# A change to a kernel

A Trainium2 kernel in raw Bass. Each change is traced through the code before it is run; then its result is given, and at the end why.

## The inputs

From the reference program:

~~~python
D_MODEL = 1024
BATCH = 1
SEQ = 1024
DEPTH = 1
N_MIXERS = 3
CHUNK = 64
Q_BLOCK = 128
RMS_EPS = 1e-6
LN_EPS = 1e-5
CONV_WIDTH = D_MODEL
CONV_K = 31
FOX_HEAD_DIM = 64
FOX_HEADS = D_MODEL // FOX_HEAD_DIM
FOX_WIDTH = FOX_HEADS * FOX_HEAD_DIM
SSM_WIDTH = D_MODEL
SSM_GROUP = 16
SSM_GROUPS = SSM_WIDTH // SSM_GROUP
SSM_STATE = 64
DT_MIN = 1e-3
DT_MAX = 1e-1
N_CONV_LAYERS = len(range(0, DEPTH, N_MIXERS))
N_FOX_LAYERS = len(range(1, DEPTH, N_MIXERS))
N_SSM_LAYERS = len(range(2, DEPTH, N_MIXERS))
kernel_name = "interleaved_conv_fox_s5_trunk"
~~~

The reference program's inputs, by name, type and shape:

~~~text
x: float32 [1, 1024, 1024]
norm_g: float32 [1, 1024]
a_w_in: float32 [1, 1024, 3072]
a_conv_w: float32 [1, 31, 1024]
a_conv_b: float32 [1, 1024]
a_ln_g: float32 [1, 1024]
a_ln_b: float32 [1, 1024]
a_w_out: float32 [1, 1024, 1024]
b_w_in: float32 [0, 1024, 4112]
b_f_bias: float32 [0, 16]
b_q_norm: float32 [0, 64]
b_k_norm: float32 [0, 64]
b_w_out: float32 [0, 1024, 1024]
c_w_in: float32 [0, 1024, 2048]
c_log_dt: float32 [0, 64]
c_a_re: float32 [0, 64, 64]
c_a_im: float32 [0, 64, 64]
c_b_re: float32 [0, 64, 64, 16]
c_b_im: float32 [0, 64, 64, 16]
c_c_re: float32 [0, 64, 16, 64]
c_c_im: float32 [0, 64, 16, 64]
c_d: float32 [0, 1024]
c_w_glu: float32 [0, 1024, 1024]
c_b_glu: float32 [0, 1024]
c_w_out: float32 [0, 1024, 1024]
~~~

## The kernel

This version passes the check below. Lines that stand in the diff are not repeated here, as marked.

~~~python
from contextlib import ExitStack
import concourse.bass as bass
from concourse import mybir
F32 = mybir.dt.float32
F32R = mybir.dt.float32r
ALU = mybir.AluOpType
ACT = mybir.ActivationFunctionType
P = 128
HALF = 512
RMS_EPS = 1e-6
# ... lines 11 to 20 stand in the diff
    TAPS = per_channel.shape[1] // KC - 4
    PAD = TAPS - 1
    NH = T // HALF
    TPH = HALF // P
    UNITS = [m for kind, j in STAGES for m in ([("b", j), ("a", j)] if kind == "ab" else [("g", j)])]
# ... lines 26 to 66 stand in the diff
        def sb(name, shape, dt=F32, into=ctx):
            return into.enter_context(nc.sbuf_tensor(name, shape, dt))
        def sem(name):
            return ctx.enter_context(nc.semaphore(name))
        nat = sb("nat", [P, NT, D])
        x_hi = sb("x_hi", [P, KC, T], F32R)
        x_lo = sb("x_lo", [P, KC, T], F32R)
        sgate = sb("sgate", [P, KC, T])
        raw = sb("raw", [P, 2, KC * P])
        chan = sb("chan", [P, KC * (TAPS + 4)])
        ident = sb("ident", [P, P])
        sumsq = sb("sumsq", [P, NT])
        rms = sb("rms", [P, NT])
        half_neg = sb("half_neg", [P, NT])
        stats = sb("stats", [P, NT, KC // 2, 6])
        mean_var = sb("mean_var", [P, NT, 2])
        var_eps = sb("var_eps", [P, NT])
        rstd = sb("rstd", [P, NT])
        shift = sb("shift", [P, NT])
# ... lines 86 to 103 stand in the diff
        consts_in = sem("consts_in")
        x_in = [sem(f"x_in{t}") for t in range(NT)]
        raw_in = [sem(f"raw_in{i}") for i in range(2)]
        sumsq_ready = [sem(f"sumsq_ready{t}") for t in range(NT)]
        exponent_ready = sem("exponent_ready")
        pads_ready = sem("pads_ready")
        ms_ready = sem("ms_ready")
        rms_ready = sem("rms_ready")
        xs_ready = [sem(f"xs_ready{t}") for t in range(NT)]
        xt_ready = sem("xt_ready")
        xhi_ready = sem("xhi_ready")
        xlo_ready = sem("xlo_ready")
        whi_ready = sem("whi_ready")
        wlo_ready = sem("wlo_ready")
        unit_ready = {k: sem(f"{k}_ready") for k in "abg"}
        bank_free = [sem(f"bank_free{i}") for i in range(4)]
        x1_free = sem("x1_free")
        sig_ready = sem("sig_ready")
        u_ready = sem("u_ready")
        sgate_ready = sem("sgate_ready")
        steps_done = sem("steps_done")
        prod_ready = sem("prod_ready")
        sums_done = sem("sums_done")
        ct_ready = sem("ct_ready")
        ct_copied = sem("ct_copied")
        stats_ready = sem("stats_ready")
        mv_ready = sem("mv_ready")
        veps_ready = sem("veps_ready")
        rstd_ready = sem("rstd_ready")
        shift_ready = sem("shift_ready")
        norm_dve = sem("norm_dve")
        norm_act = sem("norm_act")
        nt_ready = sem("nt_ready")
        actv_ready = sem("actv_ready")
        v_ready = sem("v_ready")
        vhi_ready = sem("vhi_ready")
        vlo_ready = sem("vlo_ready")
        y_ready = sem("y_ready")
        y_added = sem("y_added")
        y_out = sem("y_out")
        JOBS = [("x", 0, k) for k in range(KC)]
# ... lines 145 to 176 stand in the diff
        @block.sync
        def _(sp):
            for t in range(NT):
                if t == 5:
                    sp.dma_start(raw[:, 0, :], w_in[PART[UNITS[0][0]], UNITS[0][1]]).then_inc(raw_in[0], 16)
                sp.dma_start(nat[:, t, :], x[t * P:(t + 1) * P, :]).then_inc(x_in[t], 16)
            for m in range(1, NU):
                kind, j = UNITS[m]
                if m >= 2:
                    sp.wait_ge(wlo_ready, m - 1)
                sp.dma_start(raw[:, m % 2, :], w_in[PART[kind], j]).then_inc(raw_in[m % 2], 16)
            for r in range(NWO):
                m = NU + r
# ... lines 190 to 200 stand in the diff
            sp.wait_ge(y_out, 16 * NH * NT)
        @block.tensor
        def _(pe):
            def transpose_x(h, k):
                wait_bank(pe, ("x", h, k))
                for i in range(TPH):
                    t = TPH * h + i
                    pe.wait_ge(xs_ready[t], 1)
                    ins = nc.tensor.transpose(bank(("x", h, k))[:, i * P:(i + 1) * P],
                                              nat[:, t, k * P:(k + 1) * P], ident[:])
                ins.then_inc(xt_ready, 1)
            def project(m, h):
                kind, _ = UNITS[m]
                pe.wait_ge(wlo_ready, m + 1)
                wait_bank(pe, ("unit", m, h))
                for k in range(KC):
                    if m == 0:
                        pe.wait_ge(xlo_ready, KC * h + k + 1)
                    for i, (w, xx) in enumerate(terms(w_hi, w_lo, x_hi, x_lo)):
                        ins = nc.tensor.matmul(bank(("unit", m, h)), w[:, m % 3, k, :],
                                               xx[:, k, h * HALF:(h + 1) * HALF],
                                               start=(k == 0 and i == 0), stop=(k == KC - 1 and i == 2))
# ... lines 223 to 234 stand in the diff
                                              src[:, t * P:(t + 1) * P], ident[:])
# ... lines 236 to 251 stand in the diff
            for k in range(KC):
                transpose_x(0, k)
            for k in range(KC // 2):
                transpose_x(1, k)
            project(0, 0)
            for k in range(KC // 2, KC):
                transpose_x(1, k)
            project(1, 0)
            for m in range(2):
                project(m, 1)
# ... lines 262 to 294 stand in the diff
            act.dma_start(chan[:], per_channel).then_inc(consts_in, 16)
            act.dma_start(ident[:], identity).then_inc(consts_in, 16)
            def square(t):
                act.wait_ge(x_in[t], 16)
                nc.scalar.activation(sgate[:, t, :], nat[:, t, :], ACT.Square,
                                     accum_out=sumsq[:, t:t + 1]).then_inc(sumsq_ready[t], 1)
            def split_x(h, k):
                act.wait_ge(xt_ready, KC * h + k + 1)
                nc.scalar.activation(x_hi[:, k, h * HALF:(h + 1) * HALF], bank(("x", h, k)), ACT.Copy,
                                     scale=norm_g[:, k:k + 1]).then_inc(xhi_ready, 1)
            def split_w(m):
                act.wait_ge(raw_in[m % 2], 16 * (m // 2 + 1))
                if m >= 3:
                    count_used(m - 3)
                nc.scalar.activation(w_hi[:, m % 3, :, :].rearrange("p k n -> p (k n)"), raw[:, m % 2, :],
                                     ACT.Copy).then_inc(whi_ready, 1)
            def count_used(m):
                kind, _ = UNITS[m]
                act.wait_ge(unit_ready[kind], NH * nth(kind, m))
            def read_unit(m, h):
                kind, j = UNITS[m]
                act.wait_ge(unit_ready[kind], NH * (nth(kind, m) - 1) + h + 1)
                if kind == "b":
                    if j >= 1:
                        act.wait_ge(u_ready, NH * (j - 1) + h + 1)
                    nc.scalar.activation(sig[:, h, :], bank(("unit", m, h)), ACT.Sigmoid).then_inc(sig_ready, 1)
                    act.wait_ge(sig_ready, NH * j + h + 1)
                    act.sem_inc(free(("unit", m, h)), 1)
                else:
# ... lines 324 to 344 stand in the diff
            split_w(0)
            for k in range(KC):
                split_x(0, k)
                if k in (1, 4):
                    square(6 + k // 4)
            split_w(1)
            for k in range(KC):
                if k == 4:
                    read_unit(0, 0)
                split_x(1, k)
            made = 0
# ... lines 356 to 364 stand in the diff
                    product(made)
                    made += 1
                if UNITS[m][0] != "a" and m > 0:
                    read_unit(m, 0)
                while made < quota:
                    product(made)
# ... lines 371 to 417 stand in the diff
            nc.vector.memset(u[:, :, 0:PAD], 0.0).then_inc(pads_ready, 1)
            dve.wait_ge(pads_ready, 1)
            def square(t):
                dve.wait_ge(x_in[t], 16)
                nc.vector.tensor_tensor_reduce(out=sgate[:, t, :], in0=nat[:, t, :], in1=nat[:, t, :], scale=1.0,
                                               scalar=0.0, op0=ALU.mult, op1=ALU.add,
                                               accum_out=sumsq[:, t:t + 1]).then_inc(sumsq_ready[t], 1)
            def scale_x(t):
                dve.wait_ge(rms_ready, t + 1)
                nc.vector.tensor_scalar(nat[:, t, :], nat[:, t, :], rms[:, t:t + 1], None,
                                        ALU.mult).then_inc(xs_ready[t], 1)
            def split_x(h, k):
                dve.wait_ge(xhi_ready, KC * h + k + 1)
                part = slice(h * HALF, (h + 1) * HALF)
                nc.vector.scalar_tensor_tensor(x_lo[:, k, part], bank(("x", h, k)), norm_g[:, k:k + 1],
                                               x_hi[:, k, part].bitcast(F32), ALU.mult,
                                               ALU.subtract).then_inc(xlo_ready, 1)
                dve.wait_ge(xlo_ready, KC * h + k + 1)
                dve.sem_inc(free(("x", h, k)), 1)
            def split_w(m):
                dve.wait_ge(whi_ready, m + 1)
                nc.vector.tensor_tensor(w_lo[:, m % 3, :, :].rearrange("p k n -> p (k n)"), raw[:, m % 2, :],
                                        w_hi[:, m % 3, :, :].rearrange("p k n -> p (k n)").bitcast(F32),
                                        ALU.subtract).then_inc(wlo_ready, 1)
            def conv_in(m, h):
                _, j = UNITS[m]
# ... lines 444 to 500 stand in the diff
            square(3)
            scale_x(2)
            scale_x(3)
            square(5)
            for k in range(KC):
                split_x(0, k)
                if k == 3:
                    split_w(0)
                    scale_x(4)
            split_w(1)
            for k in range(KC):
                split_x(1, k)
            conv_in(1, 0)
            total = len(STEPS)
            done = 0
            for m in range(NU):
                if m + 2 < NU:
                    split_w(m + 2)
                quota = steps_by[m]
                middle = (done + quota) // 2
                if m > 0 and UNITS[m - 1][0] == "a":
                    if done < quota and UNITS.index(("a", STEPS[done][0])) < m - 1:
                        step(done)
                        done += 1
                    conv_in(m - 1, 1)
                while done < middle:
                    step(done)
                    done += 1
                if UNITS[m][0] == "a" and m > 1:
                    conv_in(m, 0)
                while done < quota:
                    step(done)
# ... lines 533 to 579 stand in the diff
                pool.wait_ge(sumsq_ready[t], 1)
                nc.gpsimd.tensor_scalar(sumsq[:, part], sumsq[:, part], 1.0 / D, RMS_EPS, ALU.mult,
                                        ALU.add).then_inc(ms_ready, 1)
                pool.wait_ge(ms_ready, t + 1)
                nc.gpsimd.tensor_tensor(rms[:, part], sumsq[:, part], half_neg[:, part],
                                        ALU.pow).then_inc(rms_ready, 1)
                if t > 4:
# ... lines 587 to 614 stand in the diff
    from concourse.bass_utils import run_bass_kernel_spmd
    def arr(name):
        return np.asarray(inputs[name])
    x = arr("x")[0]
    T, D = x.shape
    KC = D // P
    w_in, w_out = arr("a_w_in")[0], arr("a_w_out")[0]
    conv_w = arr("a_conv_w")[0]
    w_in = w_in.reshape(KC, P, 3, KC, P).transpose(2, 3, 1, 0, 4).reshape(3, KC, P, KC * P)
    w_out = w_out.reshape(KC // 2, 2, P, D // HALF, HALF).transpose(3, 0, 2, 1, 4)
    def by_channel(v):
        return v.reshape(KC, P).T
    per_channel = np.concatenate(
        [conv_w.reshape(-1, KC, P).transpose(2, 1, 0).reshape(P, -1)]
        + [by_channel(arr(n)[0]) for n in ("a_conv_b", "a_ln_g", "a_ln_b", "norm_g")], axis=1)
    arrays = {k: np.ascontiguousarray(v) for k, v in {
        "x": x, "w_in": w_in, "w_out": w_out, "per_channel": per_channel,
        "identity": np.eye(P, dtype=np.float32)}.items()}
    nc = bacc.Bacc("TRN2", target_bir_lowering=False, num_devices=1)
    aps = [nc.dram_tensor(k, v.shape, F32, kind="ExternalInput").ap() for k, v in arrays.items()]
    out = nc.dram_tensor("y", [T, D], F32, kind="ExternalOutput").ap()
    gated_conv_layer(nc, *aps, out)
    r = run_bass_kernel_spmd(nc, [arrays], core_ids=[0])
    return r.results[0]["y"].reshape(1, T, D)
~~~

## The check

Each version is built for the chip and then run in the instruction-level simulator with its race detector on. The run must end, and the outputs must be finite and agree with the reference within bounds. A version can fail by a data race, a semaphore race, a deadlock, NaN or inf, wrong values, a read of memory that it has not written, or a refusal by the build. The simulator fills memory that was never written with NaN and refuses most reads of bytes that still belong to an earlier tile. The race detector takes semaphore waits and drains, with what follows from them, as order. Queue order serves between TensorE's matmuls and transposes, except in the row-tile case below; on another engine it does not order a compute instruction's write after an earlier compute instruction's read, whatever the distance. It also counts as data races, when nothing orders them, two engines on one PSUM bank and 32-partition quadrant, reads included; two matmuls from different row tiles of one tiling mode into one bank and quadrant; and two Pool instructions in which different Q7 cores both read or both write the same 16 partitions, the cores being counted from each operand's start partition. A wait on an engine's compute instruction covers its earlier compute instructions. Most reads of SBUF or PSUM bytes last written under another tensor's name are refused, padding included.

## Change 1, to the kernel above

~~~diff
--- before.py
+++ after.py
@@ -11,10 +11,14 @@
 LN_EPS = 1e-5
 STAGES = [("ab", 0), ("ab", 1), ("ab", 2), ("ab", 3), ("ab", 4), ("g", 0), ("ab", 5), ("g", 1),
           ("ab", 6), ("g", 2), ("ab", 7), ("g", 3), ("g", 4), ("g", 5), ("g", 6), ("g", 7)]
-POOL_PARTS = [(0, 9), (1, 31), (3, 31), (6, 31)]
-VECTOR_TILES = [0, 2, 4, 5, 7]
-PRODUCTS_A_UNIT = 4.4
-UNIT_US, SPLIT_US, CONV_IN_US, STEP_US = 10.45, 1.2, 0.75, 1.205
+GPSIMD_PARTS = [(0, (0, 1), range(0, 9)), (1, (0, 1), range(0, 31)), (3, (0, 1), range(0, 31)),
+                (6, (0,), range(0, 31)), (6, (1,), range(0, 31))]
+VECTOR_PARTS = [(0, (0,), range(9, 31)), (0, (1,), range(9, 31)), (2, (0, 1), range(0, 31)),
+                (4, (0, 1), range(0, 31)), (5, (0, 1), range(0, 31)), (7, (0,), range(0, 31)),
+                (7, (1,), range(0, 31))]
+LATE = [(6, 1), (7, 1)]
+UNIT_US, SPLIT_US, CONV_IN_US, STEP_US, SUM_US = 10.45, 1.2, 0.75, (0.68, 1.205), (1.25, 2.38)
+STREAM_STEPS, STREAM_PRODUCTS = 3, 3
 def gated_conv_layer(nc, x, w_in, w_out, per_channel, identity, out):
     T, D = x.shape
     NT, KC = T // P, D // P
@@ -26,41 +30,56 @@
     NU = len(UNITS)
     PART = {"a": 0, "b": 1, "g": 2}
     AHEAD = 2
-    POOL_TAPS = dict(POOL_PARTS)
-    STEPS = []
-    for j in VECTOR_TILES:
-        own_taps = range(POOL_TAPS.get(j, 0), TAPS)
-        STEPS += [(j, k) for k in own_taps] + [(j, "join")] + [(j, "pool")] * (j in POOL_TAPS)
-    STEP_END = {j: max(n for n, (i, _) in enumerate(STEPS) if i == j) + 1 for j in VECTOR_TILES}
-    PRODUCTS = [(j, k) for j, count in POOL_PARTS for k in range(count)]
-    PRODUCT_END = {j: max(n for n, (i, _) in enumerate(PRODUCTS) if i == j) + 1 for j, _ in POOL_PARTS}
-    SUM_END = {j: PRODUCT_END[j] - i - 1 for i, (j, _) in enumerate(POOL_PARTS)}
-    def by_unit(work, room):
+    STEPS = [(j, halves, k) for j, halves, taps in VECTOR_PARTS for k in [*taps, "join"]]
+    LATER = [n for n, (j, _, _) in enumerate(STEPS) if j == VECTOR_PARTS[2][0]][12]
+    STEPS.insert(LATER, (0, (0, 1), "gpsimd"))
+    FIRST_TAP = {(j, h): taps[0] for j, halves, taps in VECTOR_PARTS for h in halves}
+    STEP_END = {(j, h): n + 1 for n, (j, halves, _) in enumerate(STEPS) for h in halves}
+    VECTOR_TILES = sorted({j for j, _, _ in VECTOR_PARTS}, key=lambda j: STEP_END[j, 0])
+    GPSIMD_TILES = sorted({j for j, _, _ in GPSIMD_PARTS})
+    PRODUCTS = [(j, halves, k) for j, halves, taps in GPSIMD_PARTS for k in taps]
+    PRODUCT_END = {(j, h): n + 1 for n, (j, halves, _) in enumerate(PRODUCTS) for h in halves}
+    SUM_OF, SUM_END = [], {}
+    for i, (j, halves, taps) in enumerate(GPSIMD_PARTS):
+        base = len(SUM_OF) - i
+        SUM_OF += [base + max(k, 1) for k in taps]
+        SUM_END.update({(j, h): SUM_OF[-1] for h in halves})
+    def by_unit(work, room, cost):
         counts, n, rest = [], 0, 0.0
         for m in range(NU):
             rest += room(m)
-            while rest >= 1 and n < len(work) and UNITS.index(("a", work[n][0])) < m:
-                n, rest = n + 1, rest - 1
+            while n < len(work):
+                j, halves, _ = work[n]
+                us = cost[len(halves) - 1]
+                early = j == 0 and halves == (0,)
+                if rest < us or not (early or UNITS.index(("a", j)) < m):
+                    break
+                n, rest = n + 1, rest - us
             rest = min(rest, 1.0)
             counts.append(n)
         return counts
     def step_room(m):
-        us = UNIT_US - SPLIT_US * (m + 2 < NU)
-        us -= CONV_IN_US * ((UNITS[m][0] == "a") + (m > 0 and UNITS[m - 1][0] == "a"))
-        return us / STEP_US
-    steps_by = by_unit(STEPS, step_room)
-    products_by = by_unit(PRODUCTS, lambda m: PRODUCTS_A_UNIT)
+        us = UNIT_US if m > 1 else UNIT_US / 2
+        us -= SPLIT_US * (m + 2 < NU)
+        return us - CONV_IN_US * ((UNITS[m][0] == "a") + (m > 0 and UNITS[m - 1][0] == "a"))
+    steps_by = by_unit(STEPS, step_room, STEP_US)
+    products_by = by_unit(PRODUCTS, lambda m: UNIT_US, SUM_US)
     TRANSPOSE_AFTER = {}
     for j in range(KC):
-        m = 0
-        while m < NU - 1 and ((j in STEP_END and steps_by[m] < STEP_END[j])
-                              or (j not in STEP_END and products_by[max(m - 1, 0)] < PRODUCT_END[j])):
-            m += 1
-        TRANSPOSE_AFTER.setdefault(m, []).append(j)
-    AFTER = {j: m for m, tiles in TRANSPOSE_AFTER.items() for j in tiles}
+        for h in range(NH):
+            if (j, h) in LATE:
+                continue
+            m = 0
+            while m < NU - 1 and (((j, h) in STEP_END and steps_by[m] < STEP_END[j, h])
+                                  or ((j, h) not in STEP_END
+                                      and products_by[max(m - 1, 0)] < PRODUCT_END[j, h])):
+                m += 1
+            TRANSPOSE_AFTER.setdefault(m, []).append((j, h))
+    AFTER = {jh: m for m, tiles in TRANSPOSE_AFTER.items() for jh in tiles}
     STATS_AFTER = {}
-    for g in range(KC // 2):
-        STATS_AFTER.setdefault(min(NU, max(AFTER[2 * g], AFTER[2 * g + 1]) + 1), []).append(g)
+    for g in range(KC // 2 - 1):
+        last = max(AFTER[j, h] for j in (2 * g, 2 * g + 1) for h in range(NH))
+        STATS_AFTER.setdefault(min(NU, last + 1), []).append(g)
     NWO = NH * KC // 2
     ctx = ExitStack()
     with ctx:
@@ -86,18 +105,16 @@
         conv_w = chan[:, 0:KC * TAPS].rearrange("p (j k) -> p j k", k=TAPS)
         conv_b, ln_g, ln_b, norm_g = (
             chan[:, KC * (TAPS + i):KC * (TAPS + i + 1)] for i in range(4))
+        sig = sb("sig", [P, 2, HALF])
         first = ExitStack()
         with first:
             w_hi = sb("w_hi", [P, 3, KC, P], F32R, first)
             w_lo = sb("w_lo", [P, 3, KC, P], F32R, first)
             u = sb("u", [P, 4, PAD + T], F32, first)
-            sig = sb("sig", [P, NH, HALF], F32, first)
             dconv = sb("dconv", [P, T], F32, first)
             pconv = sb("pconv", [P, 2, T], F32, first)
             prod = sb("prod", [P, 3, T], F32, first)
-        wo_hi = sb("wo_hi", [P, KC, D], F32R)
-        wo_lo = sb("wo_lo", [P, KC, D], F32R)
-        act_v = sb("act_v", [P, NH, HALF])
+        wo = [(sb(f"wo_hi{n}", [P, KC, HALF], F32R), sb(f"wo_lo{n}", [P, KC, HALF], F32R)) for n in range(D // HALF)]
         acc = ctx.enter_context(nc.psum_tensor("acc", [P, 4, HALF], F32))
         mm = ctx.enter_context(nc.psum_tensor("mm", [P, 4, HALF], F32))
         acc2 = [acc[:, 0:2, :].rearrange("p a b -> p (a b)"), acc[:, 2:4, :].rearrange("p a b -> p (a b)")]
@@ -145,32 +162,47 @@
         JOBS += [("unit", 0, 0), ("unit", 1, 0), ("unit", 0, 1), ("unit", 1, 1)]
         for m in range(2, NU):
             JOBS += [("unit", m, 0), ("unit", m, 1)]
-            JOBS += [("conv", j, h) for j in TRANSPOSE_AFTER.get(m, []) for h in range(NH)]
-        JOBS += [("norm", k, h) for k in range(KC) for h in range(NH)]
-        NUMBER = {job: n for n, job in enumerate(JOBS)}
-        CONV_ORDER = [j for kind, j, h in JOBS if kind == "conv" and h == 0]
+            JOBS += [("conv", *jh) for jh in TRANSPOSE_AFTER.get(m, [])]
+        ROUND4 = len(JOBS)
+        JOBS += [("norm", k, 0) for k in range(KC)] + [("conv", *jh) for jh in LATE]
+        JOBS += [("norm", k, 1) for k in range(KC)]
+        BANK, USES = {}, [0] * 4
+        USE = {}
+        for n, job in enumerate(JOBS):
+            BANK[job] = n % 4 if n < ROUND4 else (n - ROUND4) % 2
+            USE[job] = USES[BANK[job]]
+            USES[BANK[job]] += 1
+        CONV_JOBS = [(j, h) for kind, j, h in JOBS if kind == "conv"]
+        CT = {jh: n + 1 for n, jh in enumerate(CONV_JOBS)}
+        OUTPUTS = [(t, n) for h in range(NH) for n in range(D // HALF) for t in range(TPH * h, TPH * (h + 1))]
+        A, M = "acc", "mm"
+        OUT_BANK = [(A, 0), (A, 2), (M, 2), (M, 3), (A, 1), (A, 3), (A, 0), (A, 2),
+                    (M, 2), (M, 3), (M, 0), (M, 1), (A, 1), (A, 3), (A, 0), (A, 2)]
+        def out_bank(q):
+            which, b = OUT_BANK[q]
+            return (acc if which == A else mm)[:, b, :]
         def bank(job):
             if job[:2] == ("x", 1):
                 return acc[:, job[2] % 4, :]
-            return mm[:, NUMBER[job] % 4, :]
+            return mm[:, BANK[job], :]
         def free(job):
             if job[:2] == ("x", 1):
                 return x1_free
-            return bank_free[NUMBER[job] % 4]
+            return bank_free[BANK[job]]
         def wait_bank(pe, job):
             if job[:2] == ("x", 1):
                 if job[2] >= 4:
                     pe.wait_ge(x1_free, job[2] - 3)
-                return
-            n = NUMBER[job]
-            if n >= 4:
-                pe.wait_ge(bank_free[n % 4], n // 4)
+            elif USE[job]:
+                pe.wait_ge(bank_free[BANK[job]], USE[job])
         def nth(kind, m):
             return sum(k == kind for k, _ in UNITS[:m + 1])
-        def pool_slot(j):
-            return [i for i, _ in POOL_PARTS].index(j) % 2
-        def u_in(j, k):
-            return u[:, j % 4, k:k + T]
+        def gpsimd_slot(j):
+            return GPSIMD_TILES.index(j) % 2
+        def columns(halves):
+            return slice(HALF * halves[0], HALF * (halves[-1] + 1))
+        def u_in(j, halves, k):
+            return u[:, j % 4, k + HALF * halves[0]:k + HALF * (halves[-1] + 1)]
         def terms(hi1, lo1, hi2, lo2):
             return ((hi1, hi2), (hi1, lo2), (lo1, hi2))
         block = ctx.enter_context(nc.Block())
@@ -190,11 +222,10 @@
                 sp.wait_ge(wlo_ready, m - 1)
                 sp.dma_start(raw[:, m % 2, :].rearrange("p (k n) -> p k n", k=2),
                              w_out[r // (KC // 2), r % (KC // 2)]).then_inc(raw_in[m % 2], 16)
-            sp.wait_ge(nt_ready, KC * NH)
             for t in range(NT):
+                sp.wait_ge(nt_ready, KC * (t // TPH + 1))
                 sp.dma_start(nat[:, t, :], x[t * P:(t + 1) * P, :]).then_inc(x_in[t], 16)
-            for q in range(NH * NT):
-                n, t = divmod(q, NT)
+            for q, (t, n) in enumerate(OUTPUTS):
                 sp.wait_ge(y_added, q + 1)
                 sp.dma_start(out[t * P:(t + 1) * P, n * HALF:(n + 1) * HALF],
                              nat[:, t, n * HALF:(n + 1) * HALF]).then_inc(y_out, 16)
@@ -223,12 +254,12 @@
                 ins.then_inc(unit_ready[kind], 1)
             def transpose_conv(j, h):
                 wait_bank(pe, ("conv", j, h))
-                if j in STEP_END:
-                    pe.wait_ge(steps_done, STEP_END[j])
+                if (j, h) in STEP_END:
+                    pe.wait_ge(steps_done, STEP_END[j, h])
                     src = dconv[:, :]
                 else:
-                    pe.wait_ge(sums_done, SUM_END[j])
-                    src = pconv[:, pool_slot(j), :]
+                    pe.wait_ge(sums_done, SUM_END[j, h])
+                    src = pconv[:, gpsimd_slot(j), :]
                 for i in range(TPH):
                     t = TPH * h + i
                     ins = nc.tensor.transpose(bank(("conv", j, h))[:, i * P:(i + 1) * P],
@@ -236,16 +267,16 @@
                 ins.then_inc(ct_ready, 1)
             def transpose_norm(k, h):
                 wait_bank(pe, ("norm", k, h))
-                pe.wait_ge(norm_dve, NT // 2)
-                pe.wait_ge(norm_act, NT // 2)
+                pe.wait_ge(norm_dve, TPH // 2 * (h + 1))
+                pe.wait_ge(norm_act, TPH // 2 * (h + 1))
                 for i in range(TPH):
                     t = TPH * h + i
                     ins = nc.tensor.transpose(bank(("norm", k, h))[:, i * P:(i + 1) * P],
                                               nat[:, t, k * P:(k + 1) * P], ident[:])
                 ins.then_inc(nt_ready, 1)
             def out_product(dst, t, n, k):
-                for i, (v, w) in enumerate(terms(x_hi, x_lo, wo_hi, wo_lo)):
-                    ins = nc.tensor.matmul(dst, v[:, k, t * P:(t + 1) * P], w[:, k, n * HALF:(n + 1) * HALF],
+                for i, (v, w) in enumerate(terms(x_hi, x_lo, *wo[n])):
+                    ins = nc.tensor.matmul(dst, v[:, k, t * P:(t + 1) * P], w[:, k, :],
                                            start=(k == 0 and i == 0), stop=(k == KC - 1 and i == 2))
                 return ins
             pe.wait_ge(consts_in, 32)
@@ -262,33 +293,39 @@
             for m in range(2, NU):
                 project(m, 0)
                 project(m, 1)
-                for j in TRANSPOSE_AFTER.get(m, []):
-                    for h in range(NH):
-                        transpose_conv(j, h)
+                for j, h in TRANSPOSE_AFTER.get(m, []):
+                    transpose_conv(j, h)
+            pe.wait_ge(steps_done, STEP_END[7, 0])
+            for b in (2, 3):
+                pe.wait_ge(bank_free[b], USES[b])
             for k in range(KC + AHEAD):
                 if k < KC:
-                    for h in range(NH):
-                        transpose_norm(k, h)
+                    transpose_norm(k, 0)
                 if k >= AHEAD:
                     pe.wait_ge(vlo_ready, k - AHEAD + 1)
                     pe.wait_ge(wlo_ready, NU + (k - AHEAD) // 2 + 1)
-                    for t in range(4):
-                        ins = out_product(acc[:, t, :], t, 0, k - AHEAD)
+                    for q in range(TPH):
+                        ins = out_product(out_bank(q), *OUTPUTS[q], k - AHEAD)
                         if k == KC + AHEAD - 1:
                             ins.then_inc(y_ready, 1)
-            for q in range(4, NH * NT):
-                n, t = divmod(q, NT)
-                if q == NT:
-                    pe.wait_ge(wlo_ready, NU + NWO)
-                if q < 8:
-                    last = ("norm", KC - 1, 0)
-                    uses = sum(i % 4 == q % 4 for i in range(len(JOBS)))
-                    pe.wait_ge(bank_free[q % 4], uses)
+            for j, h in LATE:
+                transpose_conv(j, h)
+            pe.wait_ge(wlo_ready, NU + NWO)
+            for q in range(TPH, NH * NT):
+                if OUT_BANK[q] in OUT_BANK[:q]:
+                    before = max(i for i in range(q) if OUT_BANK[i] == OUT_BANK[q])
+                    pe.wait_ge(y_added, before + 1)
+                elif OUT_BANK[q][0] == M:
+                    b = OUT_BANK[q][1]
+                    pe.wait_ge(bank_free[b], USES[b])
                 else:
-                    pe.wait_ge(y_added, q - 7)
-                dst = (acc if q % 8 < 4 else mm)[:, q % 4, :]
+                    pe.wait_ge(steps_done, len(STEPS))
                 for k in range(KC):
-                    ins = out_product(dst, t, n, k)
+                    if q == 2 * TPH:
+                        pe.wait_ge(vlo_ready, KC + k + 1)
+                    ins = out_product(out_bank(q), *OUTPUTS[q], k)
+                    if q in (6, 7) and k % 2:
+                        transpose_norm(4 * (q - 6) + k // 2, 1)
                 ins.then_inc(y_ready, 1)
         @block.scalar
         def _(act):
@@ -324,21 +361,20 @@
                     nc.scalar.activation(sgate[:, j, h * HALF:(h + 1) * HALF], bank(("unit", m, h)),
                                          ACT.Silu).then_inc(free(("unit", m, h)), 1)
             def product(n):
-                j, k = PRODUCTS[n]
+                j, halves, k = PRODUCTS[n]
                 if k == 0:
                     act.wait_ge(u_ready, NH * (j + 1))
                 if n >= 3:
-                    j0, k0 = PRODUCTS[n - 3]
-                    act.wait_ge(sums_done, SUM_END[j0] - (POOL_TAPS[j0] - 1) + max(k0, 1))
-                nc.scalar.activation(prod[:, n % 3, :], u_in(j, k), ACT.Identity, scale=conv_w[:, j, k:k + 1],
+                    act.wait_ge(sums_done, SUM_OF[n - 3])
+                nc.scalar.activation(prod[:, n % 3, 0:HALF * len(halves)], u_in(j, halves, k), ACT.Identity,
+                                     scale=conv_w[:, j, k:k + 1],
                                      bias=conv_b[:, j:j + 1] if k == 0 else 0.0).then_inc(prod_ready, 1)
             def copy_conv(j, h):
-                i = NH * CONV_ORDER.index(j) + h
-                act.wait_ge(ct_ready, i + 1)
+                act.wait_ge(ct_ready, CT[j, h])
                 nc.scalar.activation(nat[:, TPH * h:TPH * (h + 1), j * P:(j + 1) * P],
                                      bank(("conv", j, h)).rearrange("p (t c) -> p t c", c=P),
                                      ACT.Copy).then_inc(ct_copied, 1)
-                act.wait_ge(ct_copied, i + 1)
+                act.wait_ge(ct_copied, CT[j, h])
                 act.sem_inc(free(("conv", j, h)), 1)
             for t in (0, 2, 4):
                 square(t)
@@ -356,9 +392,8 @@
             for m in range(NU):
                 if m + 2 < NU:
                     split_w(m + 2)
-                for j in TRANSPOSE_AFTER.get(m - 1, []):
-                    for h in range(NH):
-                        copy_conv(j, h)
+                for j, h in TRANSPOSE_AFTER.get(m - 1, []):
+                    copy_conv(j, h)
                 quota = products_by[m]
                 middle = (made + quota) // 2
                 while made < middle:
@@ -371,47 +406,69 @@
                     made += 1
                 if UNITS[m][0] != "a":
                     read_unit(m, 1)
-            while made < len(PRODUCTS):
+            while made < PRODUCT_END[6, 0]:
                 product(made)
                 made += 1
-            for j in TRANSPOSE_AFTER[NU - 1]:
-                for h in range(NH):
-                    copy_conv(j, h)
+            for j, h in TRANSPOSE_AFTER[NU - 1]:
+                copy_conv(j, h)
             def split_wo(r):
                 m = NU + r
                 n, kp = divmod(r, KC // 2)
                 act.wait_ge(raw_in[m % 2], 16 * (m // 2 + 1))
-                nc.scalar.activation(wo_hi[:, 2 * kp:2 * kp + 2, n * HALF:(n + 1) * HALF],
+                nc.scalar.activation(wo[n][0][:, 2 * kp:2 * kp + 2, :],
                                      raw[:, m % 2, :].rearrange("p (k n) -> p k n", k=2),
                                      ACT.Copy).then_inc(whi_ready, 1)
+            def normalise(h):
+                act.wait_ge(shift_ready, h + 1)
+                for t in range(TPH * h + TPH // 2, TPH * (h + 1)):
+                    nc.scalar.activation(nat[:, t, :], nat[:, t, :], ACT.Identity, scale=rstd[:, t:t + 1],
+                                         bias=shift[:, t:t + 1]).then_inc(norm_act, 1)
+            def act_norm(k, h):
+                n = KC * h + k
+                act.wait_ge(nt_ready, n + 1)
+                if n >= 2:
+                    act.wait_ge(v_ready, n - 1)
+                nc.scalar.activation(sig[:, n % 2, :], bank(("norm", k, h)), ACT.Silu, scale=ln_g[:, k:k + 1],
+                                     bias=ln_b[:, k:k + 1]).then_inc(actv_ready, 1)
+                act.wait_ge(actv_ready, n + 1)
+                act.sem_inc(free(("norm", k, h)), 1)
+            def split_v(k, h):
+                act.wait_ge(v_ready, KC * h + k + 1)
+                part = slice(HALF * h, HALF * (h + 1))
+                nc.scalar.activation(x_hi[:, k, part], sgate[:, k, part], ACT.Copy).then_inc(vhi_ready, 1)
             count_used(NU - 1)
-            act.wait_ge(prod_ready, len(PRODUCTS))
-            act.wait_ge(steps_done, len(STEPS))
-            act.wait_ge(ct_ready, NH * KC)
+            act.wait_ge(prod_ready, PRODUCT_END[1, 1])
+            act.wait_ge(steps_done, STEP_END[5, 1])
             act.wait_ge(u_ready, NH * KC)
-            for r in range(2):
-                split_wo(r)
-            act.wait_ge(shift_ready, 1)
-            for t in range(NT // 2, NT):
-                nc.scalar.activation(nat[:, t, :], nat[:, t, :], ACT.Identity, scale=rstd[:, t:t + 1],
-                                     bias=shift[:, t:t + 1]).then_inc(norm_act, 1)
-            def act_norm(k, h):
-                act.wait_ge(nt_ready, NH * k + h + 1)
-                if k >= 1:
-                    act.wait_ge(v_ready, NH * (k - 1) + h + 1)
-                nc.scalar.activation(act_v[:, h, :], bank(("norm", k, h)), ACT.Silu, scale=ln_g[:, k:k + 1],
-                                     bias=ln_b[:, k:k + 1]).then_inc(actv_ready, 1)
-                act.wait_ge(actv_ready, NH * k + h + 1)
-                act.sem_inc(free(("norm", k, h)), 1)
+            split_wo(0)
+            normalise(0)
             for k in range(KC + 1):
                 if k < KC:
-                    for h in range(NH):
-                        act_norm(k, h)
+                    act_norm(k, 0)
+                if k in (0, 2, 4):
+                    split_wo(1 + k // 2)
+                for _ in range(STREAM_PRODUCTS):
+                    if made < len(PRODUCTS):
+                        product(made)
+                        made += 1
                 if k > 0:
-                    act.wait_ge(v_ready, NH * k)
-                    nc.scalar.activation(x_hi[:, k - 1, :], sgate[:, k - 1, :], ACT.Copy).then_inc(vhi_ready, 1)
-                if k < NWO - 2:
-                    split_wo(k + 2)
+                    split_v(k - 1, 0)
+            while made < len(PRODUCTS):
+                product(made)
+                made += 1
+            act.wait_ge(prod_ready, len(PRODUCTS))
+            act.wait_ge(sums_done, SUM_OF[-1])
+            act.wait_ge(steps_done, len(STEPS))
+            for j, h in LATE:
+                copy_conv(j, h)
+            for r in range(KC // 2, NWO):
+                split_wo(r)
+            normalise(1)
+            for k in range(KC + 1):
+                if k < KC:
+                    act_norm(k, 1)
+                if k > 0:
+                    split_v(k - 1, 1)
         @block.vector
         def _(dve):
             nc.vector.memset(half_neg[:], -0.5).then_inc(exponent_ready, 1)
@@ -444,57 +501,95 @@
                 dve.wait_ge(unit_ready["a"], NH * j + h + 1)
                 dve.wait_ge(sig_ready, NH * j + h + 1)
                 if j >= 4:
-                    if j - 4 in STEP_END:
-                        dve.wait_ge(steps_done, STEP_END[j - 4])
-                    if j - 4 in PRODUCT_END:
-                        dve.wait_ge(prod_ready, PRODUCT_END[j - 4])
+                    if (j - 4, 1) in STEP_END:
+                        dve.wait_ge(steps_done, STEP_END[j - 4, 1])
+                    if (j - 4, 1) in PRODUCT_END:
+                        dve.wait_ge(prod_ready, PRODUCT_END[j - 4, 1])
                 nc.vector.tensor_tensor(u[:, j % 4, PAD + h * HALF:PAD + (h + 1) * HALF], bank(("unit", m, h)),
                                         sig[:, h, :], ALU.mult).then_inc(u_ready, 1)
                 dve.wait_ge(u_ready, NH * j + h + 1)
                 dve.sem_inc(free(("unit", m, h)), 1)
             def step(n):
-                j, k = STEPS[n]
-                begin = POOL_TAPS.get(j, 0)
-                if k in ("join", "pool"):
+                j, halves, k = STEPS[n]
+                cols = columns(halves)
+                even, odd = (acc[:, b + halves[0]:b + halves[-1] + 1, :].rearrange("p a b -> p (a b)")
+                             for b in (0, 2))
+                if k in ("join", "gpsimd"):
                     dve.wait_ge(steps_done, n)
-                    other = acc2[(TAPS - 1) % 2]
-                    if k == "pool":
-                        dve.wait_ge(sums_done, SUM_END[j])
-                        other = pconv[:, pool_slot(j), :]
-                    nc.vector.tensor_tensor(dconv[:, :], other, dconv[:, :], ALU.add).then_inc(steps_done, 1)
+                    other = even
+                    if k == "gpsimd":
+                        dve.wait_ge(sums_done, SUM_END[j, 1])
+                        other = pconv[:, gpsimd_slot(j), cols]
+                    nc.vector.tensor_tensor(dconv[:, cols], other, dconv[:, cols], ALU.add).then_inc(steps_done, 1)
                     return
+                begin = FIRST_TAP[j, halves[0]]
                 if k == begin:
-                    dve.wait_ge(u_ready, NH * (j + 1))
+                    dve.wait_ge(u_ready, 1 if j == 0 and halves == (0,) else NH * (j + 1))
                 if n == 0:
                     dve.wait_ge(x1_free, KC)
                 if n >= 2:
                     dve.wait_ge(steps_done, n if k == begin else n - 1)
                 w = conv_w[:, j, k:k + 1]
+                dst = odd if k % 2 else even
                 if k == 0:
-                    ins = nc.vector.tensor_scalar(acc2[0], u_in(j, k), w, conv_b[:, j:j + 1], ALU.mult, ALU.add)
+                    ins = nc.vector.tensor_scalar(dst, u_in(j, halves, k), w, conv_b[:, j:j + 1], ALU.mult, ALU.add)
                 elif k < begin + 2:
-                    ins = nc.vector.tensor_scalar(acc2[k % 2], u_in(j, k), w, None, ALU.mult)
+                    ins = nc.vector.tensor_scalar(dst, u_in(j, halves, k), w, None, ALU.mult)
                 else:
-                    dst = acc2[k % 2]
+                    running = dst
                     if k == TAPS - 2:
-                        dst = dconv[:, :]
-                        before = [i for i in VECTOR_TILES if STEP_END[i] < STEP_END[j]]
+                        dst = dconv[:, cols]
+                        before = [i for i in VECTOR_TILES if STEP_END[i, 0] < STEP_END[j, 0]]
                         if before:
-                            dve.wait_ge(ct_ready, NH * (CONV_ORDER.index(before[-1]) + 1))
-                    ins = nc.vector.scalar_tensor_tensor(dst, u_in(j, k), w, acc2[k % 2], ALU.mult, ALU.add)
+                            dve.wait_ge(ct_ready, CT[before[-1], halves[-1]])
+                    ins = nc.vector.scalar_tensor_tensor(dst, u_in(j, halves, k), w, running, ALU.mult, ALU.add)
                 ins.then_inc(steps_done, 1)
             def split_wo(r):
                 m = NU + r
                 n, kp = divmod(r, KC // 2)
                 dve.wait_ge(whi_ready, m + 1)
-                part = (slice(None), slice(2 * kp, 2 * kp + 2), slice(n * HALF, (n + 1) * HALF))
-                nc.vector.tensor_tensor(wo_lo[part], raw[:, m % 2, :].rearrange("p (k n) -> p k n", k=2),
-                                        wo_hi[part].bitcast(F32), ALU.subtract).then_inc(wlo_ready, 1)
-            def take_stats(g):
-                need = max(CONV_ORDER.index(2 * g), CONV_ORDER.index(2 * g + 1)) + 1
-                dve.wait_ge(ct_copied, NH * need)
-                for t in range(NT):
+                hi, lo = (w[:, 2 * kp:2 * kp + 2, :] for w in wo[n])
+                nc.vector.tensor_tensor(lo, raw[:, m % 2, :].rearrange("p (k n) -> p k n", k=2), hi.bitcast(F32),
+                                        ALU.subtract).then_inc(wlo_ready, 1)
+            def take_stats(g, tiles=range(NT)):
+                need = max(CT[j, tiles[-1] // TPH] for j in (2 * g, 2 * g + 1))
+                dve.wait_ge(ct_copied, need)
+                for t in tiles:
                     nc.vector.bn_stats(stats[:, t, g, :], nat[:, t, 2 * g * P:2 * (g + 1) * P]).then_inc(stats_ready, 1)
+            def moments(h):
+                tiles = range(TPH * h, TPH * (h + 1))
+                take_stats(KC // 2 - 1, tiles)
+                dve.wait_ge(stats_ready, NT * (KC // 2 - 1) + TPH * (h + 1))
+                for t in tiles:
+                    nc.vector.bn_aggr(mean_var[:, t, :],
+                                      stats[:, t, :, :].rearrange("p g s -> p (g s)")).then_inc(mv_ready, 1)
+            def normalise(h):
+                dve.wait_ge(rstd_ready, h + 1)
+                part = slice(TPH * h, TPH * (h + 1))
+                nc.vector.scalar_tensor_tensor(shift[:, part], mean_var[:, part, 0], -1.0, rstd[:, part], ALU.mult,
+                                               ALU.mult).then_inc(shift_ready, 1)
+                for t in range(TPH * h, TPH * h + TPH // 2):
+                    nc.vector.tensor_scalar(nat[:, t, :], nat[:, t, :], mean_var[:, t, 0:1], rstd[:, t:t + 1],
+                                            ALU.subtract, ALU.mult).then_inc(norm_dve, 1)
+            def gate(k, h):
+                n = KC * h + k
+                part = slice(h * HALF, (h + 1) * HALF)
+                dve.wait_ge(actv_ready, n + 1)
+                job = ("unit", UNITS.index(("g", k)), h)
+                dve.wait_ge(free(job), USE[job] + 1)
+                nc.vector.tensor_tensor(sgate[:, k, part], sig[:, n % 2, :], sgate[:, k, part],
+                                        ALU.mult).then_inc(v_ready, 1)
+            def split_v(k, h):
+                part = slice(h * HALF, (h + 1) * HALF)
+                dve.wait_ge(vhi_ready, KC * h + k + 1)
+                nc.vector.tensor_tensor(x_lo[:, k, part], sgate[:, k, part], x_hi[:, k, part].bitcast(F32),
+                                        ALU.subtract).then_inc(vlo_ready, 1)
+            def add_x(q):
+                t, n = OUTPUTS[q]
+                dve.wait_ge(x_in[t], 32)
+                dve.wait_ge(y_ready, q + 1)
+                part = (slice(None), t, slice(n * HALF, (n + 1) * HALF))
+                nc.vector.tensor_tensor(nat[part], out_bank(q), nat[part], ALU.add).then_inc(y_added, 1)
             square(1)
             scale_x(0)
             scale_x(1)
@@ -533,47 +628,53 @@
                     done += 1
                 for g in STATS_AFTER.get(m, []):
                     take_stats(g)
+            while done < STEP_END[7, 0]:
+                step(done)
+                done += 1
+            for g in STATS_AFTER.get(NU, []):
+                take_stats(g)
+            moments(0)
+            split_wo(0)
+            normalise(0)
+            for k in range(KC + 1):
+                if k < KC:
+                    gate(k, 0)
+                if k in (0, 2, 4):
+                    split_wo(1 + k // 2)
+                for _ in range(STREAM_STEPS):
+                    if done < total:
+                        step(done)
+                        done += 1
+                if k > 0:
+                    split_v(k - 1, 0)
             while done < total:
                 step(done)
                 done += 1
-            for r in range(2):
+            moments(1)
+            for r in range(KC // 2, NWO):
                 split_wo(r)
-            for g in STATS_AFTER.get(NU, []):
-                take_stats(g)
-            dve.wait_ge(stats_ready, NT * KC // 2)
-            for t in range(NT):
-                nc.vector.bn_aggr(mean_var[:, t, :], stats[:, t, :, :].rearrange("p g s -> p (g s)")).then_inc(mv_ready, 1)
-            dve.wait_ge(rstd_ready, 1)
-            nc.vector.scalar_tensor_tensor(shift[:], mean_var[:, :, 0], -1.0, rstd[:], ALU.mult,
-                                           ALU.mult).then_inc(shift_ready, 1)
-            for t in range(NT // 2):
-                nc.vector.tensor_scalar(nat[:, t, :], nat[:, t, :], mean_var[:, t, 0:1], rstd[:, t:t + 1],
-                                        ALU.subtract, ALU.mult).then_inc(norm_dve, 1)
+            normalise(1)
+            for q in range(6):
+                add_x(q)
             for k in range(KC + 1):
                 if k < KC:
-                    for h in range(NH):
-                        part = slice(h * HALF, (h + 1) * HALF)
-                        dve.wait_ge(actv_ready, NH * k + h + 1)
-                        dve.wait_ge(free(("unit", UNITS.index(("g", k)), h)),
-                                    NUMBER[("unit", UNITS.index(("g", k)), h)] // 4 + 1)
-                        nc.vector.tensor_tensor(sgate[:, k, part], act_v[:, h, :], sgate[:, k, part],
-                                                ALU.mult).then_inc(v_ready, 1)
+                    gate(k, 1)
                 if k > 0:
-                    dve.wait_ge(vhi_ready, k)
-                    nc.vector.tensor_tensor(x_lo[:, k - 1, :], sgate[:, k - 1, :], x_hi[:, k - 1, :].bitcast(F32),
-                                            ALU.subtract).then_inc(vlo_ready, 1)
-                if k < NWO - 2:
-                    split_wo(k + 2)
-            for q in range(NH * NT):
-                n, t = divmod(q, NT)
-                if n == 0:
-                    dve.wait_ge(x_in[t], 32)
-                dve.wait_ge(y_ready, q + 1)
-                part = (slice(None), t, slice(n * HALF, (n + 1) * HALF))
-                src = (acc if q % 8 < 4 else mm)[:, q % 4, :]
-                nc.vector.tensor_tensor(nat[part], src, nat[part], ALU.add).then_inc(y_added, 1)
+                    split_v(k - 1, 1)
+                if k == 4:
+                    add_x(6)
+            for q in range(7, NH * NT):
+                add_x(q)
         @block.gpsimd
         def _(pool):
+            def inverse_deviation(h):
+                part = slice(TPH * h, TPH * (h + 1))
+                pool.wait_ge(mv_ready, TPH * (h + 1))
+                nc.gpsimd.tensor_scalar(var_eps[:, part], mean_var[:, part, 1], 1.0, LN_EPS, ALU.mult,
+                                        ALU.add).then_inc(veps_ready, 1)
+                pool.wait_ge(veps_ready, h + 1)
+                nc.gpsimd.tensor_tensor(rstd[:, part], var_eps[:, part], half_neg[:, part],
+                                        ALU.pow).then_inc(rstd_ready, 1)
             pool.wait_ge(exponent_ready, 1)
             for t in range(NT):
                 part = slice(t, t + 1)
@@ -587,28 +688,29 @@
                     pool.wait_ge(rms_ready, t + 1)
                     nc.gpsimd.tensor_scalar(nat[:, t, :], nat[:, t, :], rms[:, t:t + 1], 0.0, ALU.mult,
                                             ALU.add).then_inc(xs_ready[t], 1)
-            n = 0
-            for i, (j, count) in enumerate(POOL_PARTS):
-                dst = pconv[:, i % 2, :]
+            n, p = 0, 0
+            for j, halves, taps in GPSIMD_PARTS:
+                dst = pconv[:, gpsimd_slot(j), columns(halves)]
+                i = GPSIMD_TILES.index(j)
                 if i >= 2:
-                    j0 = POOL_PARTS[i - 2][0]
-                    if j0 in STEP_END:
-                        pool.wait_ge(steps_done, STEP_END[j0])
+                    held = (GPSIMD_TILES[i - 2], halves[-1])
+                    if held in STEP_END:
+                        pool.wait_ge(steps_done, STEP_END[held])
                     else:
-                        pool.wait_ge(ct_ready, NH * (CONV_ORDER.index(j0) + 1))
-                for k in range(1, count):
-                    p = PRODUCTS.index((j, k))
-                    pool.wait_ge(prod_ready, p + 1)
-                    if k > 1:
-                        pool.wait_ge(sums_done, n)
-                    nc.gpsimd.tensor_tensor(dst, prod[:, (p - 1) % 3, :] if k == 1 else dst, prod[:, p % 3, :],
-                                            ALU.add).then_inc(sums_done, 1)
-                    n += 1
-            pool.wait_ge(mv_ready, NT)
-            nc.gpsimd.tensor_scalar(var_eps[:], mean_var[:, :, 1], 1.0, LN_EPS, ALU.mult,
-                                    ALU.add).then_inc(veps_ready, 1)
-            pool.wait_ge(veps_ready, 1)
-            nc.gpsimd.tensor_tensor(rstd[:], var_eps[:], half_neg[:], ALU.pow).then_inc(rstd_ready, 1)
+                        pool.wait_ge(ct_ready, CT[held])
+                for k in taps:
+                    if k > 0:
+                        pool.wait_ge(prod_ready, p + 1)
+                        if k > 1:
+                            pool.wait_ge(sums_done, n)
+                        width = slice(0, HALF * len(halves))
+                        nc.gpsimd.tensor_tensor(dst, prod[:, (p - 1) % 3, width] if k == 1 else dst,
+                                                prod[:, p % 3, width], ALU.add).then_inc(sums_done, 1)
+                        n += 1
+                    p += 1
+                    if (j, halves, k) == (6, (1,), 5):
+                        inverse_deviation(0)
+            inverse_deviation(1)
 def kernel(**inputs):
     import numpy as np
     import concourse.bacc as bacc
~~~

### Trace

1. Hunks in order.
 - Constants: the GpSimd and Vector work is cut into (tile, halves, taps) parts. New LATE, SUM_US and STREAM_*.
 - Schedule tables: STEPS with an inserted "gpsimd" step; STEP_END and PRODUCT_END per (tile, half); SUM_OF; by_unit now weighs cost.
 - Buffers: `sig` moves out of `first`, `act_v` goes, `wo` becomes four tensors over `first`.
 - JOBS, BANK, USE, CT, OUT_BANK: mm banks 0 and 1 serve the last round.
 - sync: x reload per half, y stores in OUTPUTS order.
 - PE: per-half transposes, late conv transposes, new output banks.
 - ACT: half products, split_wo, normalise(h), products after it.
 - DVE: half steps, moments(h), normalise(h), gate, add_x.
 - Pool: inverse_deviation(h), the first call inside the tap loop, the second after it.

2. Steps. Parts give 23+23+32+32+32+32+32 entries plus one inserted, 207 in all. The inserted step stands before tile 2's k=12. Does it break the accumulator chain? Say it is number L: k=12 is L+1 and waits `steps_done >= L`, which covers k=10 at L-2. The insert itself waits L. Tile 2 touches dconv first at k=29, after `ct_ready` of tile 0's CT. The chain holds.

3. Early steps of tile 0, half 0: `dve.wait_ge(u_ready, 1 ...)`. `u_in` ends at column 30+512, so only half 0 and the padding are read. acc is guarded by `dve.wait_ge(x1_free, KC)`, and conv_in(1, 0) is issued before the m loop. Closed.

4. Overlay, in bytes from the start of `first`: w_hi 0–12288, w_lo to 24576, u to 41440, dconv to 45536, pconv to 53728, prod to 66016. The wo tensors take 16384 each. wo[0] therefore ends at 32768, covering w_hi, w_lo, u slot 0 and part of slot 1 (slot 2 starts at 24576+8432=33008). Late work reads u slots 2 and 3 (tiles 6 and 7). ACT waits count_used, `PRODUCT_END[1, 1]` and `STEP_END[5, 1]` before writing wo[0], and DVE's lo write follows `whi_ready`. No clash here.

5. sig as the norm buffer: act_norm n waits `v_ready >= n-1`, so gate n-2 has read the slot; the first two uses follow `u_ready >= 16`. Ordered.

6. PSUM: the first outputs take acc 0, acc 2, mm 2, mm 3. PE waits `STEP_END[7, 0]` and bank_free 2 and 3. The remaining steps of (7, (1,)) use acc 1 and 3. Disjoint banks.

7. prod slots: SUM_OF for part 0 is 1,1,2,…,8; part 1 starts at base 9-1=8 with 9,9,10,…. Product n waits `SUM_OF[n - 3]`, the sum that read that slot. Fine.

8. How many products has ACT issued when it reaches normalise(0)? UNITS: b0..a4 are 0–9, g0 10, b5 a5 11–12, g1 13, b6 a6 14–15, g2 16, b7 a7 17–18, g3..g7 19–23, so NU=24. PRODUCTS: 9+31+31 full ones at 2.38, then 31+31 halves at 1.25; PRODUCT_END[6, 0]=102, total 133.
 - m=0 and 1: a0 has index 1, so nothing qualifies; rest is capped at 1.0.
 - m=2: 1+10.45=11.45, four at 9.52, 1.93 left, capped to 1.0; n=4. The same repeats, n=4(m-1); tile availability never binds (tile 3 begins at n=40, m=12).
 - m=18: n=68. m=19: three full (7.14), 4.31 left, three halves (3.75), 0.56 left; n=74.
 - m=20: 11.01, eight halves, 1.01 capped to 1.0; n=82.
 - m=21: 11.45, nine halves, 0.20 left; n=91.
 - m=22: 10.65, eight, 0.65 left; n=99.
 - m=23: 11.10, eight (nine need 11.25); n=107.
 So products_by[23]=107, and ACT's m loop stops with products 0..106 issued. `while made < PRODUCT_END[6, 0]` adds none, since 107 exceeds 102. TRANSPOSE_AFTER[23] does exist: products_by[22]=99 is below 102, so it holds (6, 0).

9. Which taps of part (6, (1,)) are then available? Indices 102..106, so k=0..4. Pool's counter p is incremented once per tap, k=0 included. At k=5, p=107, and `pool.wait_ge(prod_ready, p + 1)` asks for 108. Only after that sum comes `if (j, halves, k) == (6, (1,), 5): inverse_deviation(0)`.

10. Can ACT issue product 107 before it needs that result? After the m loop its order is copy_conv for (6, 0), count_used and the waits, `split_wo(0)`, `normalise(0)`, and only then the k loop with `product(made)`. normalise(0) begins `act.wait_ge(shift_ready, h + 1)`, that is 1. The sole writer of shift is DVE's normalise(h), first called as normalise(0), after `dve.wait_ge(rstd_ready, h + 1)`. rstd_ready rises only in inverse_deviation; the other call stands after the whole tap loop.
 The cycle: ACT waits for shift from DVE, DVE for rstd from Pool, Pool for prod_ready 108 from ACT. ACT's queue is strict FIFO by the Trainium skill's page on the PSUM buffer, and a wait stands in its stream before the product.

11. Could float rounding alter 107? The margins are 0.15 or more at m=23 and at least 0.19 at every earlier boundary that decides a count. The cap removes carried error. TAPS=31 follows from CONV_K=31. The count stands.

12. Remaining places, briefly. normalise(1) and LATE come after the block and are never reached. bank_free increments form one chain per bank, since PE waits USE before each next use. norm_dve and norm_act rise by two per half, matching `TPH // 2 * (h + 1)`.

13. Weighing: nothing refused or unordered was found earlier in the run. The three-engine cycle of step 10 depends on counts fixed at build time, so it occurs on every schedule: ACT stops in normalise(0), one product short of what Pool needs. The forecast is a hang.

Verdict before the run: it deadlocks (chance of passing: 4 in 100).

### Result

The version deadlocked.

~~~text
DeadlockException: Deadlock detected!
simulate(): machine quiescent with 11 timeline(s) still parked — deadlock:
  Core 0: DVE waits for PL, PL waits for ACT, ACT waits for DVE.
  Core 0: DVE is stuck at I-3591 (TensorScalarPtr, kernel.py:569): rstd_ready (Sem155) is 0 and must be >= 1. PL I-4101 (TensorTensor, kernel.py:676) would add 1, but comes 3 instructions after I-4096, where PL is stuck; 1 more instruction would add to it.
  Core 0: PL is stuck at I-4096 (EventSemaphore, just before kernel.py:707): prod_ready (Sem148) is 107 and must be >= 108. ACT I-2719 (Activation, kernel.py:369) would add 1, but comes 5 instructions after I-2710, where ACT is stuck; 25 more instructions would add to it.
  Core 0: ACT is stuck at I-2710 (Activation, kernel.py:424): shift_ready (Sem156) is 0 and must be >= 1. DVE I-3591 (TensorScalarPtr, kernel.py:569) would add 1, but DVE is stuck at it; 1 more instruction would add to it.
  Core 0: PE is stuck at I-1663 (EventSemaphore, just before kernel.py:274): norm_dve (Sem157) 
~~~

## Trying a fix

Steps 8 to 10 found this. PL at I-4096 has prod_ready 107 and needs 108; ACT at I-2710 and DVE at I-3591 wait for shift_ready and rstd_ready. ACT's pre-normalise loop must reach Pool's tap 5, whatever the quota.

~~~diff
--- before.py
+++ after.py
@@ -407,5 +407,5 @@
                 if UNITS[m][0] != "a":
                     read_unit(m, 1)
-            while made < PRODUCT_END[6, 0]:
+            while made < PRODUCT_END[6, 0] + 6:
                 product(made)
                 made += 1
~~~

ACT now issues product 107 before normalise(0). That product waits only for SUM_OF[104], tap 2's sum, which Pool makes before its call, so the cycle opens and 25 products remain for the stream's 27 places. The risk is in the stretch never run before: bank reuse, late copies, interleaved norm transposes and the overlay. Traced in order, its waits close and no second cycle appears. Chance of passing: 88 in 100.

The patched version passed the check.

The run confirms that the cycle is gone and that the late part, which the failing run never reached, passes; it was not run on a chip. The patch cures the fault: ACT issues product 107 before `normalise(0)` at any quota. It gives up that one product's place in the stream. Lowering Pool's test from tap 5 to tap 4 would also serve, but would rest on a quota of at least 107.

## Why change 1 failed

A wait holds everything behind it on its queue, so a producer must issue, before it waits for a result, every input which that result's maker takes in first. The rule comes from the code and from the strict FIFO of these queues. Before the change ACT ran `while made < len(PRODUCTS)` ahead of its wait for the shift, so Pool lacked nothing. A chip would hang too; not run.

The trace in hindsight. The forecast was right. Steps 8 to 10 decided it and hold: the recount of the per-unit budget gives the counts, and the hang is the one forecast. Step 11's doubt about rounding is settled by the count in the message. Step 4 closes only the overlay of `wo[0]`; the failing run stops before `wo[1]` is written, and only the patched version reaches that part.

To carry over. When a result needed mid-stream is made inside another engine's loop, compute how many inputs the producer has issued before its own wait on that result, and compare that count with the one the loop demands.
